# A change to a kernel

A Trainium2 kernel in raw Bass. Each change is traced through the code before it is run; then its result is given, and at the end why.

## The inputs

From the reference program:

~~~python
D_MODEL = 1024
BATCH = 1
SEQ = 512
DEPTH = 2
GRID_W = 64
CTX_LEN = 256
MIX_WIDTH = D_MODEL
NA_HEADS = 6
NA_HEAD_DIM = 64
NA_WIDTH = NA_HEADS * NA_HEAD_DIM
NA_WIN_H = 8
NA_WIN_W = 16
NA_QBLOCK = 16
NA_STRIP = NA_QBLOCK + NA_WIN_W
DIFF_HEADS = 4
DIFF_QK_DIM = 48
DIFF_V_DIM = 2 * DIFF_QK_DIM
DIFF_WIDTH = DIFF_HEADS * DIFF_V_DIM
DIFF_QBLOCK = 128
ROPE_BASE = 10000.0
CONV_WIDTH = MIX_WIDTH - NA_WIDTH - DIFF_WIDTH
CONV_TAPS = 31
COL_SPLITS = (NA_WIDTH, NA_WIDTH, DIFF_WIDTH, DIFF_WIDTH,
              NA_WIDTH, NA_WIDTH, DIFF_WIDTH, DIFF_WIDTH,
              CONV_WIDTH, CONV_WIDTH, CONV_WIDTH)
IN_COLS = 4 * NA_WIDTH + 4 * DIFF_WIDTH + 3 * CONV_WIDTH
EPS = 1e-6
NEG_INF = -1e30
CHUNK = 64
NORM_EPS = 1e-6
FFN_HALF = 0.5
D_FF = 2816
A_HEAD_DIM = 64
A_WIDTH = D_MODEL // 2
A_HEADS = A_WIDTH // A_HEAD_DIM
W_LORA = 64
A_LORA = 64
G_LORA = 128
GN_EPS = 64e-5
A_PROJ = 3 * A_WIDTH + W_LORA + A_LORA + G_LORA
B_WIDTH = D_MODEL // 2
B_BLOCKS = 8
def setup_inputs(seed=0):
    out = dict(first_inputs(seed))
    for name, value in second_inputs(seed + 1).items():
        if name != "x":
            out[name + "_2"] = value
    return out
def setup_inputs(seed=0):
    import zlib
    import numpy as np
    out = dict(_drawn_inputs(seed))
    spreads = {}
    factors = {'na_rpb': 8.0,
     'diff_lq1': 3.847,
     'diff_lk1': 3.18,
     'conv_b': 3.907,
     'conv_ln_b': 6.978,
     'l0_k_k_2': 34.151,
     'l0_k_a_2': 4.872,
     'l0_lnx_b_2': 5.23,
     'l0_gate_a_b_2': 8.0,
     'l0_gate_x_b_2': 8.0,
     'l0_ffn2_post_g_2': 3.397,
     'l1_ffn1_post_g_2': 3.596,
     'l1_ffn2_pre_g_2': 3.256,
     'l1_ffn2_post_g_2': 4.622,
     'l1_mix_post_g_2': 3.031}
    for name, (base, spread) in spreads.items():
        noise = np.random.default_rng([zlib.crc32(name.encode()), seed]).standard_normal(out[name].shape)
        drawn = base * np.exp(spread * noise) if base else spread * noise
        out[name] = __import__('jax').numpy.asarray(drawn.astype(out[name].dtype))
    for name, factor in factors.items():
        out[name] = (out[name] * factor).astype(out[name].dtype)
    return out
~~~

## The kernel

This version passes the check below. Parts that the changes do not touch are left out, as marked.

~~~python
import itertools
import math
from contextlib import ExitStack
import numpy as np
import concourse.bass as bass
from concourse import mybir
P = 128
D = 1024
DT = D // P
T = 512
TC = 256
TA = T + TC
# ... lines 13 to 16 left out
WIN_H, WIN_W = 8, 16
DF_HEADS, DF_QK = 4, 48
DF_V = 2 * DF_QK
# ... lines 20 to 29 left out
HD = 64
CH = 128
NCH = T // CH
LEVELS = [1, 2, 4, 8, 16, 32, 64]
SB_HEADS = 16
EPS = 1e-6
# ... lines 36 to 55 left out
    at, out = 0, {}
# ... lines 57 to 61 left out
CONSTS, N_CONST = {}, 0
# ... lines 63 to 111 left out
    def sig(self, name, *event, by=1):
        if name not in self.sems:
            self.sems[name] = self.new("s_" + name)
        self.count[name] = self.count.get(name, 0) + by
        self.latest = (self.sems[name], self.count[name])
        if event:
            self.value[event] = self.latest
        return self.sems[name], by
    def also(self, *event):
        self.value[event] = self.latest
    def at(self, *event):
        return self.value[event] if self.final else (None, 0)
    def last(self):
        return self.latest
# ... lines 126 to 128 left out
    def wait_ge(self, sem, value):
        if self.final and self.reached.get(id(sem), 0) < value:
            self.reached[id(sem)] = value
            self.e.wait_ge(sem, value)
class Mute:
    def then_inc(self, sem, by):
        return self
# ... lines 136 to 142 stand in the diff
    ALU = mybir.AluOpType
    ACT = mybir.ActivationFunctionType
    X_AXIS = mybir.AxisListType.X
    ADD, SUB, MUL, MAX = ALU.add, ALU.subtract, ALU.mult, ALU.max
    ctx = ExitStack()
    with ctx:
        def sb(name, shape, dtype=f32):
            return ctx.enter_context(nc.sbuf_tensor(name, shape, dtype))
        counts = Counts(lambda name: ctx.enter_context(nc.semaphore(name)))
        sig, also, at, last = counts.sig, counts.also, counts.at, counts.last
# ... lines 153 to 164 left out
        psum = ctx.enter_context(nc.psum_tensor("banks", [P, 4096], f32))
        banks = [psum[:, 512 * i:512 * i + 512] for i in range(8)]
        def C(name, rows=P):
# ... lines 168 to 173 left out
        class Area:
            made = 0
            def __init__(self, start=None):
                self.at = work_at if start is None else start
                self.end = (h_at + 4 * 2 * DT * TA) if start is not None and start < work_at else work_at + 4 * WORK
            def take(self, *shape, dtype=f32):
                Area.made += 1
                t = nc.alloc_sbuf_tensor_at(f"area{Area.made}", [P, *shape], dtype, offset=self.at)
                self.at += 4 * int(np.prod(shape))
                self.at += -self.at % 32
                assert self.at <= self.end, (self.at - self.end) / 4
                return t[tuple(slice(None) for _ in range(len(shape) + 1))]
# ... lines 186 to 195 left out
        mods, gs, gp, lam_cols = [], [], [], []
# ... lines 197 to 203 left out
        stat = small[:, 256:480]
# ... lines 205 to 208 left out
        def fence(q, e, who, where):
            e.drain().then_inc(*sig("fence_" + who, "fence", who, where))
# ... lines 211 to 231 left out
        def split_bufs(n):
            hi, lo = split_sb[slots[split_no[n]][0]]
# ... lines 234 to 252 left out
        def rest_of_weights(q, e, n, more=None, dve=False):
            while q.w <= ahead(n, more):
                m = q.w
                q.w += 1
                if order[m][2] and dve == ("ffn" in order[m][0]):
                    hi, lo = split_bufs(m)
# ... lines 259 to 265 left out
        def mm(e, out, lhsT, rhs, first, stop):
            return e.matmul(out, lhsT, rhs, start=first, stop=stop, skip_group_check=True)
# ... lines 268 to 271 left out
        def turned(e, out, in_):
            k = in_.shape[0]
            return e.transpose(out, in_, ident[0:k, 0:k])
        class Groups:
            made = turns = 0
        eps = const[:, CONSTS["eps"][0]:CONSTS["eps"][0] + 1]
        class Squares:
# ... lines 279 to 286 left out
            def square(self, q, e, s, j, src):
# ... lines 288 to 333 left out
            def root(self, q, e, s):
# ... lines 335 to 341 left out
        class Norm:
# ... lines 343 to 362 left out
            def act(self, q, e):
                for s in range(len(spans(self.total))):
                    for i, j, c0, c1 in self.each(s):
                        q.wait_ge(*at(self.tag, "full", i))
                        e.activation(h_hi[:, j, c0:c1], self.full[i % 3][:, 0:c1 - c0], ACT.Identity,
                                     bias=self.shift(j, s)).then_inc(*sig("h_hi", self.tag, "hi", i))
# ... lines 369 to 383 left out
            def lo(self, q, e, i):
                s, j = i // DT, i % DT
                c0, c1 = spans(self.total)[s]
                q.wait_ge(*at(self.tag, "hi", i))
                e.scalar_tensor_tensor(h_lo[:, j, c0:c1], self.full[i % 3][:, 0:c1 - c0], self.shift(j, s),
                                       h_hi[:, j, c0:c1].bitcast(f32), ADD, SUB).then_inc(
                    *sig("h_lo", self.tag, "lo", i))
            def pool(self, q, e, first, lead):
                if self.squares.on_pe:
                    return
                for s in range(len(spans(self.total))):
                    for j in range(1, DT - 1):
                        self.squares.added(q, e, s, j)
                    rest_of_weights(q, e, first, lead - 1)
# ... lines 398 to 422 left out
            def pool(self, q, e):
                for j in range(1, DT - 1):
                    self.squares.added(q, e, 0, j)
# ... lines 426 to 482 left out
            def pool(self, q, e, first, lead):
                rest_of_weights(q, e, first, lead - 1)
                if self.unscaled:
                    self.norm.pool(q, e)
                    rest_of_weights(q, e, first + lead + 1, 0)
# ... lines 488 to 631 left out
            def pool(self, q, e):
                for n in self.p.pieces:
                    rest_of_weights(q, e, n)
        class ProjectOut:
# ... lines 636 to 648 left out
            def steps(self, q, e):
                steps = list(self.lead)
# ... lines 651 to 705 left out
            def pool(self, q, e):
                for m in range(DT):
                    for n, _ in self.names[m]:
                        rest_of_weights(q, e, n)
                    if self.final and 1 < m:
                        for s in range(len(spans(self.total))):
                            self.squares.added(q, e, s, m - 1)
            def finished(self):
                return "projected", self.group(DT - 1, len(spans(self.total)) - 1)
        class Split:
            def __init__(self, tag, tiles):
                self.tag, self.tiles = tag, tiles
            def hi(self, q, e, i):
                hi, lo, src = self.tiles[i]
# ... lines 720 to 723 left out
            def lo(self, q, e, name, i):
                hi, lo, src = self.tiles[i]
                q.wait_ge(*at(self.tag, "z hi", i))
                e.tensor_tensor(lo, src, hi.bitcast(f32), SUB).then_inc(*sig(name, self.tag, "z lo", i))
# ... lines 728 to 730 left out
            def pool(self, q, e):
                for i in range(0, len(self.tiles), 2):
                    self.lo(q, e, "z_lo_pool", i)
# ... lines 734 to 816 left out
            def pool(self, q, e):
                for project, out in self.halves:
                    for n in project.pieces:
                        rest_of_weights(q, e, n)
                    out.pool(q, e)
# ... lines 822 to 934 left out
        class NaStage:
            KEYS = (0, GRID_W, 3 * GRID_W, 4 * GRID_W)
# ... lines 937 to 958 left out
            def st(self, k):
                return stat[:, 16 * (k % 4):16 * (k % 4) + 16]
# ... lines 961 to 984 left out
            def scores_pe(self, q, e, k):
# ... lines 986 to 988 left out
                for part in range(2):
                    for i in range(2):
                        h = slice(64 * i, 64 * i + 64)
                        if b < 4:
                            keys = (T, TA) if part else (self.KEYS[b], self.KEYS[b] + 256)
                            queries = slice(b * P, (b + 1) * P)
                        else:
                            keys, queries = (T, TA), slice(T + part * P, T + (part + 1) * P)
# ... lines 997 to 1057 left out
            def exp_act(self, q, e, k):
                p, b = self.steps[k]
                st = self.st(k)
                for i in range(2):
# ... lines 1062 to 1065 left out
                    for u in range(2):
# ... lines 1067 to 1069 left out
                        e.activation(s[:, c], src[:, c], ACT.Exp, bias=st[:, n:n + 1],
                                     accum_out=st[:, 8 + 2 * i + u:9 + 2 * i + u]).then_inc(
# ... lines 1072 to 1090 left out
            def max_dve(self, q, e, k):
                p, b = self.steps[k]
                st = self.st(k)
# ... lines 1094 to 1096 left out
                for i in range(2):
# ... lines 1098 to 1108 left out
                    else:
                        e.reduce_max(st[:, 2 * i:2 * i + 2], bank.rearrange("p (u n) -> p u n", u=2), X_AXIS).then_inc(
                            *sig("softmax"))
                        q.wait_ge(*last())
                        e.tensor_scalar(st[:, 4 + 2 * i:6 + 2 * i], st[:, 2 * i:2 * i + 2], -1.0, None, MUL).then_inc(
                            *sig("softmax", self.tag, "max", k, i))
            def sums_dve(self, q, e, k):
                p, b = self.steps[k]
                st = self.st(k)
                q.wait_ge(*at(self.tag, "exp", k, 0))
                q.wait_ge(*at(self.tag, "exp", k, 1))
                if b < 4:
                    both = st[:, 8:12].rearrange("p (i u) -> p i u", i=2)
                    e.tensor_tensor(st[:, 0:2], both[:, :, 0], both[:, :, 1], ADD).then_inc(*sig("softmax"))
                    q.wait_ge(*last())
                    e.reciprocal(st[:, 12:14], st[:, 0:2]).then_inc(*sig("softmax"))
                else:
                    e.reciprocal(st[:, 12:16], st[:, 8:12]).then_inc(*sig("softmax"))
                also(self.tag, "one over", k)
            def diag_pool(self, q, e, k):
                p, b = self.steps[k]
                st = self.st(k)
# ... lines 1131 to 1133 left out
                for n in range(2 if b < 4 else 4):
                    at4 = 2 * n if b < 4 else n
                    e.tensor_scalar(self.diag[k % 3][:, at4, :], ident, st[:, 12 + n:13 + n], None, MUL).then_inc(
# ... lines 1137 to 1151 left out
            def fetch_bias(self, q, e, p):
                if p == 2:
                    q.wait_ge(*at(self.tag, "max", self.steps.index((0, 3)), 1))
                e.dma_start(self.bias[p % 2].rearrange("p i b n -> p (i b n)"), ins[f"rpb{self.l}"][p]).then_inc(
                    *sig(f"rpb{p % 2}", self.tag, "bias", p, by=16))
            def pool(self, q, e):
                for p in range(2):
                    q.wait_ge(*at(self.norm.tag, "lo", (len(spans(TA))) * DT - 1))
                    self.fetch_bias(q, e, p)
                for project in (self.k_of, self.v_of.p, self.g_of, self.q_of):
                    for n in project.pieces:
                        rest_of_weights(q, e, n)
                for k in range(self.n):
                    self.diag_pool(q, e, k)
                    if k == self.steps.index((0, 3)):
                        self.fetch_bias(q, e, 2)
        class LateStage:
            def __init__(self, l, total, place, mix, norm, mod):
# ... lines 1170 to 1181 left out
                self.k_of = Project(names(2), P, norm, TA)
                self.v_of = ToTokens(Project(names(3), P, norm, TA), self.v, self.raw)
                self.q_of = Project(names(6), P, norm, total)
                self.g_of = Project(names(7), DF_V, norm, total)
# ... lines 1186 to 1196 stand in the diff
                self.starts = {0: PAD, T: PAD + T + PAD}
                self.n_y = T if total == T else CONV_OUT
            def conv_parts(self):
                for i, project in enumerate(self.conv_of):
                    for m, s, c0, c1, u, bank in project.each():
                        yield project, 3 * i + m, m, s, c0, c1, u, bank
            def conv_act(self, q, e):
                k = 0
                for project, m, piece, s, c0, c1, u, bank in self.conv_parts():
# ... lines 1206 to 1213 left out
                    if m >= 4:
                        q.wait_ge(*at("projected", u))
                        e.activation(self.mix[:, 3 + m, c0:c1], bank, ACT.Silu).then_inc(
# ... lines 1217 to 1260 left out
            def rope_act(self, q, e, project, name, dst):
                which = {(m, s): i for i, m, s in self.rotated(project)}
                scale = DF_QK ** -0.5 if name == "q" else 1.0
                if name == "k":
                    q.wait_ge(*at(self.tag, "glu", 2 * len(spans(self.total)) - 1))
                else:
                    for t in self.v_of.all_turns()[-2:]:
                        q.wait_ge(*at("turned", t))
                for m, s, c0, c1, u, bank in project.each():
                    round_weights(q, e, project.pieces[m])
                    q.wait_ge(*at("projected", u))
                    if c0 >= T:
                        e.activation(dst[:, m, c0:c1], bank, ACT.Copy, scale=scale).then_inc(
                            *sig("evicted_act", "evicted", u))
                    else:
# ... lines 1276 to 1279 left out
                        e.activation(self.raw[i % 2], bank, ACT.Copy, scale=scale).then_inc(
# ... lines 1281 to 1291 left out
            def rope_pool(self, q, e, project, name, dst):
                for n in project.pieces:
                    rest_of_weights(q, e, n)
                    for i, m, s in self.rotated(project):
# ... lines 1296 to 1303 left out
                        e.tensor_tensor(d, d, self.tmp[i % 2], ADD).then_inc(
                            *sig("rope", self.tag, name, "rope", i))
            def keys(self, k):
                return TC if self.steps[k][1] >= 4 else TA
            def scores(self, k):
# ... lines 1309 to 1314 stand in the diff
                self.mod_pe(q, e, 1)
                self.rope_pe(q, e, self.k_of, "k")
                self.v_of.pe(q, e)
# ... lines 1318 to 1327 left out
                for s, *_ in self.ln_parts():
                    q.wait_ge(*at(self.tag, "ln root", s))
                q.wait_ge(*at(self.tag, "q", "sin", 3))
# ... lines 1331 to 1341 stand in the diff
                        self.scores_pe(q, e, k + 1)
                    drain(q, e, k - self.n)
            def mod_pe(self, q, e, n):
                if self.mod is not None:
                    self.mod.turn_pe(q, e, banks[7], n)
            def mod_dve(self, q, e, n):
                if self.mod is not None:
                    self.mod.third_dve(q, e, n)
            def scores_pe(self, q, e, k):
                h_, i = self.steps[k]
                c = slice(i * P, (i + 1) * P)
                s = self.scores(k)
                if k >= 2:
                    q.wait_ge(*at(self.tag, "exp", k - 2, 1))
                local = self.keys(k) == TA
                for parts in zip((512, 0, 256), (256, 512, 0)) if local else ((0, 0),):
                    for w, a in enumerate(parts):
                        if w and local and a == 0:
                            q.wait_ge(*at(self.tag, "s shared", k))
                        r, keys = slice(64 * w, 64 * w + 64), a - 256 if a else T
                        t = mm(e, s[:, w, a:a + 256], self.qd[r, h_, c], self.kd[r, h_, keys:keys + 256], True, True)
                        if w == 0 and a == 512:
                            t.then_inc(*sig("diff_shared", self.tag, "s shared", k))
                t.then_inc(*sig("diff_scores", self.tag, "s", k))
# ... lines 1366 to 1384 stand in the diff
                for half in range(n // 4 + 1):
                    q.wait_ge(*at(self.tag, "copied", k, half))
# ... lines 1387 to 1402 stand in the diff
                for i in (2, 3):
                    q.wait_ge(*at(self.tag, "k", "rot", i))
                    q.wait_ge(*at(self.tag, "k", "cos", i))
                self.v_of.act(q, e)
                self.rope_act(q, e, self.q_of, "q", self.qd)
                for g, (m, s, c0, c1, u, bank) in enumerate(self.g_of.each()):
                    round_weights(q, e, self.g_of.pieces[m])
                    q.wait_ge(*at("projected", u))
                    e.activation(self.mix[0:96, 3 + m, c0:c1], bank, ACT.Silu).then_inc(
                        *sig("evicted_act", "evicted", u))
# ... lines 1413 to 1453 stand in the diff
                    for m in range(2):
                        yy, uu = self.y[:, m, 0:self.n_y], self.u[:, m, k:k + self.n_y]
                        w = col(f"conv_w{self.l}", m * TAPS + k)
                        if k == 0:
                            e.tensor_scalar(yy, uu, w, col(f"conv_b{self.l}", m), MUL, ADD).then_inc(
                                *sig("taps", self.tag, "tap", m, 0))
                        else:
                            q.wait_ge(*at(self.tag, "tap", m, k - 1))
                            e.scalar_tensor_tensor(yy, uu, w, yy, MUL, ADD).then_inc(*sig("taps", self.tag, "tap", m, k))
                        yield
            def dve(self, q, e, drain):
                self.conv_dve(q, e)
                taps = self.taps(q, e)
                for _ in range(self.taps_at[0]):
                    next(taps, None)
                self.mod_dve(q, e, 1)
                for _ in range(self.taps_at[1]):
                    next(taps, None)
                some = lambda n: lambda i: [next(taps, None) for _ in range(n)]
# ... lines 1473 to 1475 left out
                self.rope_dve(q, e, self.q_of, "q", some(self.taps_at[4]))
                for _ in taps:
                    pass
# ... lines 1479 to 1512 stand in the diff
                e.reduce_max(st[:, 2:4], self.scores(k)[:, :, 0:self.keys(k)], X_AXIS, negate=True).then_inc(
                    *sig("softmax", self.tag, "max", k))
            def combine_dve(self, q, e, k):
# ... lines 1516 to 1528 stand in the diff
                self.rope_pool(q, e, self.k_of, "k", self.kd)
                self.v_of.pool(q, e)
# ... lines 1531 to 1536 stand in the diff
            def ln_squares(self, s, w):
                return [self.ln_sq[m][:, 0:w] if s == 0 else self.ln_sq[1][:, m * TC:m * TC + w] for m in range(2)]
            def ln_root(self, s, w):
                return self.ln_sq[s][:, 0:w]
            def ln_pe(self, q, e, g):
                for s, c0, c1, w, a in self.ln_parts():
                    if g == self.ln_at["mean"]:
# ... lines 1544 to 1549 left out
                        t.then_inc(*sig("ln_mm", self.tag, "ln mean", s))
                    if g == self.ln_at["sum"][s]:
                        q.wait_ge(*at(self.tag, "ln centred", s, 1))
                        for m in range(2):
                            q.wait_ge(*at(self.tag, "ln square", s, m))
                            mm(e, banks[4 + s][:, 0:w], ones, self.ln_squares(s, w)[m], m == 0, m == 1).then_inc(
                                *sig("ln_mm", self.tag, "ln sum", s, m))
            def ln_act(self, q, e, g):
                eps = const[:, CONSTS["eps"][0]:CONSTS["eps"][0] + 1]
                for s, c0, c1, w, a in self.ln_parts():
                    if g == self.ln_at["root"][s]:
# ... lines 1561 to 1564 left out
                        e.activation(rs, banks[4 + s][:, 0:w], ACT.Ln, scale=1.0 / CONV_W, bias=eps).then_inc(
                            *sig("ln_act"))
                        q.wait_ge(*last())
                        e.activation(rs, rs, ACT.Exp, scale=-0.5).then_inc(*sig("ln_act", self.tag, "ln root", s))
                    if g == self.ln_at["square"][s]:
                        for m in range(2):
# ... lines 1571 to 1573 left out
                            e.activation(self.ln_squares(s, w)[m], self.y[:, m, a:a + w], ACT.Square).then_inc(
# ... lines 1575 to 1577 left out
            def ln_silu(self, q, e):
                for s, c0, c1, w, a in self.ln_parts():
                    for m in range(2):
                        yy = self.y[:, m, a:a + w]
                        q.wait_ge(*at(self.tag, "ln scaled", s, m))
                        e.activation(yy, yy, ACT.Silu, bias=col(f"ln_b{self.l}", m)).then_inc(
                            *sig("ln_act", self.tag, "ln silu", s, m))
            def ln_dve(self, q, e):
                for s, c0, c1, w, a in self.ln_parts():
                    q.wait_ge(*at(self.tag, "ln mean", s))
                    for m in range(2):
                        yy = self.y[:, m, a:a + w]
                        e.scalar_tensor_tensor(yy, banks[4 + s][:, 0:w], -1.0 / CONV_W, yy, MUL, ADD).then_inc(
                            *sig("ln_dve", self.tag, "ln centred", s, m))
                for s, c0, c1, w, a in self.ln_parts():
                    q.wait_ge(*at(self.tag, "ln root", s))
# ... lines 1594 to 1605 left out
        class FirstLayer:
            LAST, EARLY = 6, (0, 1, 2, 3, 4, 5, 7, 8)
            def __init__(self, l, total, x_event, mod):
                self.l, self.total, self.mod, self.tag = l, total, mod, f"layer{l}"
                base = Area(mod_end)
                mix = base.take(9, TA)
                self.norm = Norm(self.tag, TA, lambda j, s: gs[l][:, j, s:s + 1], lambda j, s: mods[l][:, j, s:s + 1],
                                 x_event, Area(mod_end + 4 * 3 * TA), on_pe=l > 0)
                if l == 0:
                    first = Area(h_at)
                    here, there = [first.take(2 * D) for _ in range(6)], Area(base.at)
# ... lines 1617 to 1619 left out
                self.na = NaStage(l, total, Area(base.at), mix, self.norm, mod_l)
                self.late = LateStage(l, total, Area(base.at), mix, self.norm, mod_l)
                if l == 0:
# ... lines 1623 to 1635 stand in the diff
                                      z, total, y, self.add.squares, self.split.ready,
                                      lead=[(0, k) for k in self.EARLY] + [(1, k) for k in self.EARLY[:W_OUT_K[0]]])
                self.first, self.LEAD = self.na.k_of.pieces[0], 2
# ... lines 1639 to 1645 left out
            def begin_dve(self, q, e):
                self.mod.begin_dve(q, e)
                q.wait_ge(*at("scale", 0))
                self.norm.dve(q, e)
            def pe(self, q, e):
                if self.l:
                    self.norm.pe(q, e)
                self.na.pe(q, e)
                fence(q, e, "pe", self.tag + " na")
                steps = self.out.steps(q, e)
# ... lines 1656 to 1664 stand in the diff
                self.na.act(q, e)
                fence(q, e, "act", self.tag + " na")
                late, out_piece = self.late, self.out.names[0][0][0]
# ... lines 1668 to 1674 stand in the diff
                        for i in self.EARLY[2 * k + 2:2 * k + 4]:
                            hi(i)
                late.act(q, e, out_piece, drain)
                hi(self.LAST)
                self.out.act(q, e)
            def dve(self, q, e):
# ... lines 1681 to 1687 stand in the diff
                self.out.dve(q, e)
            def pool(self, q, e):
                if self.l:
# ... lines 1691 to 1698 stand in the diff
            def __init__(self, tag, w_name, z, parts, gain, lead):
                self.split = Split(tag, [(*part, tile) for part, tile in zip(parts, z)])
                self.add = AddNormed(tag, T, lambda j, s: col(gain, j), y_sb, Area(post_at))
                self.out = ProjectOut(tag, lambda m: [(w_name, m, 8)], parts, T, y_sb, self.add.squares, self.split.ready,
                                      lead=lead)
                self.first = piece_no[w_name, 0]
        class EvenMixer:
            RING = 6
            LEAD = 4
            NORM_AT = {1: "mean", 3: "var", 5: "gate"}
# ... lines 1709 to 1812 left out
            def bank_free(self, q, *key):
# ... lines 1814 to 1820 left out
                keys, i = list(of), of[key] - n
# ... lines 1822 to 1856 left out
            def pe(self, q, e):
# ... lines 1858 to 1875 left out
                steps, done = self.out.out.steps(q, e), NCH - 1
# ... lines 1877 to 2110 left out
            def early_act(self, q, e, i):
# ... lines 2112 to 2119 left out
                if i in (9, 10):
                    for p in (0, 1) if i == 9 else (2, 3):
                        q.wait_ge(*at(self.tag, "made", "w", p))
                        e.activation(self.wt[:, p, :, 1:CH + 1], self.by_chunk(self.bank("w", p)), ACT.Sigmoid,
                                     bias=col("w0", p)).then_inc(*sig("rwkv_left_act", self.tag, "left", "w", p))
# ... lines 2125 to 2136 left out
            def decay_act(self, q, e, p):
# ... lines 2138 to 2143 left out
                for c in range(NCH):
                    e.activation(dec[:, c, :], self.wt[:, p, c, :], ACT.Exp, scale=-self.RATE,
                                 bias=self.tot[:, p, 2 * NCH + c:2 * NCH + c + 1]).then_inc(
                        *sig("rwkv_step", self.tag, "decay", p))
            def inverse_act(self, q, e, p):
# ... lines 2149 to 2152 left out
                for c in range(NCH):
                    e.activation(inv[:, c, :], self.wt[:, p, c, 1:CH + 1], ACT.Exp, scale=self.RATE,
                                 bias=self.tot[:, p, 3 * NCH + c:3 * NCH + c + 1]).then_inc(
# ... lines 2156 to 2203 left out
            def root_act(self, q, e, c):
                gn_eps = const[:, CONSTS["eps"][0] + 1:CONSTS["eps"][0] + 2]
                e.preload_act_table_set("natural_log_exp_and_others")
                q.wait_ge(*at(self.tag, "made", "var", c))
                e.activation(self.sa, self.bank("var", c), ACT.Ln, scale=1.0 / HD, bias=gn_eps).then_inc(
                    *sig("rwkv_left_act", self.tag, "left", "var", c))
                q.wait_ge(*last())
                e.activation(self.sa, self.sa, ACT.Exp, scale=-0.5).then_inc(*sig("rwkv_step", self.tag, "y rstd", c))
# ... lines 2212 to 2377 left out
            def masked_dve(self, q, e, c, kind, half):
                upper = C("upper").rearrange("p (a b) -> p a b", a=2)
                two = slice(2 * half, 2 * half + 2)
# ... lines 2381 to 2441 left out
                e.scalar_tensor_tensor(self.y_of(c), self.in_pairs(self.bank("mean", c)), -1.0 / HD, self.y_of(c), MUL,
                                       ADD).then_inc(*sig("rwkv_dve", self.tag, "left", "mean", c))
# ... lines 2444 to 2771 left out
            def pool(self, q, e):
                for n in self.qk_of.pieces:
                    rest_of_weights(q, e, n)
                self.v_of.pool(q, e)
                rest_of_weights(q, e, self.out.first)
                for n in range(SB_HEADS + 1):
                    if n < SB_HEADS:
                        for g, js in self.PARTS:
                            for j in js:
                                q.wait_ge(*at(self.tag, "softplus", n, g))
                                self.before(e, self.block(self.sp_t[n % 2], j)[:, 0:P]).then_inc(
                                    *sig("sb_masked", self.tag, "sp", n, j))
                    if n >= 1:
                        h = n - 1
                        for g, js in ((2, (2,)), (1, (1, 3)), (0, (0,))):
                            for j in js:
                                q.wait_ge(*at(self.tag, "weights", h, g))
                                self.before(e, self.block(self.a_t[h % 2], j)[:, 0:P]).then_inc(
                                    *sig("sb_masked", self.tag, "w", h, j))
                self.out.out.pool(q, e)
# ... lines 2792 to 2881 left out
        at, n = CONSTS[name]
# ... lines 2883 to 2893 left out
    put("eps", np.tile(np.array([[EPS, GN_EPS]], f), (P, 1)))
# ... lines 2895 to 2921 left out
        at = np.clip(q - WIN_W // 2, 0, GRID_W - WIN_W)
        ok = (k >= at) & (k < at + WIN_W)
        rows = np.broadcast_to(kr[None, :] - r[:, None] + WIN_H - 1, ok.shape)
# ... lines 2925 to 2933 left out
    def put(name, v, rows=P):
        at, n = COLUMNS[name]
# ... lines 2936 to 2951 left out
        for g, at in IN_PIECE.items():
# ... lines 2953 to 3005 left out
    at = 0
# ... lines 3007 to 3023 left out
~~~

## The check

Each version is built for the chip and then run in the instruction-level simulator with its race detector on. The run must end, and the outputs must be finite and agree with the reference within bounds. A version can fail by a data race, a semaphore race, a deadlock, NaN or inf, wrong values, a read of memory that it has not written, or a refusal by the build. The simulator fills memory that was never written with NaN and refuses most reads of bytes that still belong to an earlier tile. The race detector takes semaphore waits and drains, with what follows from them, as order. Queue order serves between TensorE's matmuls and transposes, except in the row-tile case below; on another engine it does not order a compute instruction's write after an earlier compute instruction's read, whatever the distance. It also counts as data races, when nothing orders them, two engines on one PSUM bank and 32-partition quadrant, reads included; two matmuls from different row tiles of one tiling mode into one bank and quadrant; and two Pool instructions in which different Q7 cores both read or both write the same 16 partitions, the cores being counted from each operand's start partition. A wait on an engine's compute instruction covers its earlier compute instructions. Most reads of SBUF or PSUM bytes last written under another tensor's name are refused, padding included.

## Change 1, to the kernel above

~~~diff
--- before.py
+++ after.py
@@ -136,7 +136,7 @@
     def matmul(self, *a, **k):
         return self
     transpose = activation = tensor_tensor = tensor_scalar = scalar_tensor_tensor = tensor_copy = matmul
-    memset = reciprocal = reduce_max = tensor_tensor_reduce = tensor_tensor_scan = affine_select = dma_start = drain = matmul
+    memset = reciprocal = reduce_max = reduce_sum = tensor_tensor_reduce = tensor_tensor_scan = affine_select = dma_start = drain = matmul
     preload_act_table_set = matmul
 def build(nc, ins, out_dram):
     f32, f32r = mybir.dt.float32, mybir.dt.float32r
@@ -1186,11 +1186,12 @@
                 place = Area(h_at)
                 self.p1, self.p2 = [place.take(TA) for _ in range(2)], [place.take(TA) for _ in range(2)]
                 self.pt = [place.take(TA) for _ in range(2)]
-                self.o_sb, self.o_sq = [place.take(DF_V) for _ in range(2)], place.take(DF_V)
+                two = total == TA
+                self.G = 3 if two else 2
+                self.o_m, self.o_sq = [place.take(self.G, DF_V) for _ in range(2)], place.take(self.G, DF_V)
                 self.h_end = place.at
                 self.steps = [(h_, i) for h_ in range(DF_HEADS) for i in range(total // P)]
                 self.n = len(self.steps)
-                two = total == TA
                 self.taps_at = (10, 6, 4, 2, 4) if two else (10, 6, 4, 4, 2)
                 self.ln_at = {"mean": 1, "square": (1, 3), "sum": (2, 4), "root": (2, 4), "silu": 6} if two else {
                     "mean": 0, "square": (0,), "sum": (1,), "root": (1,), "silu": 2}
@@ -1309,6 +1310,21 @@
                 return psum[:, 1536 * (k % 2):1536 * (k % 2) + 1536].rearrange("p (w n) -> p w n", w=2)
             def st(self, k):
                 return stat[:, 16 * (k % 4):16 * (k % 4) + 16]
+            def gst(self, g, i):
+                a = 64 + 32 * (g % 4) + 4 * i
+                return stat[:, a:a + self.G]
+            def sum1(self, k):
+                a = 64 + 32 * (k // self.G % 4) + k % self.G
+                return stat[:, a:a + 1]
+            def o_at(self, k):
+                return self.o_m[k // self.G % 2][:, k % self.G, :]
+            def whole(self, k):
+                return k if self.keys(k) == TA else self.whole(k - 1)
+            def last_of(self, g):
+                return g * self.G + self.G - 1
+            def closed(self, j, after):
+                g, rest = divmod(j - after, self.G)
+                return g if rest == self.G - 1 and 0 <= g < self.n // self.G else None
             def pe(self, q, e, drain):
                 for project in self.conv_of:
                     project.pe(q, e)
@@ -1331,11 +1347,11 @@
                 if self.mod is not None:
                     q.wait_ge(*at("mod third", 3))
                 self.scores_pe(q, e, 0)
-                for k in range(self.n + 4):
+                for k in range(self.n + 6):
+                    if self.closed(k, 6) is not None:
+                        self.back_pe(q, e, self.closed(k, 6))
                     if 3 <= k < self.n + 3:
                         self.values_pe(q, e, k - 3)
-                    if k >= 4:
-                        self.back_pe(q, e, k - 4)
                     if 2 <= k < self.n + 2:
                         self.turn_pe(q, e, k - 2)
                     if k + 1 < self.n:
@@ -1366,19 +1382,20 @@
             def turn_pe(self, q, e, k):
                 p = self.p1[k % 2]
                 q.wait_ge(*at(self.tag, "p", k))
-                if k >= 2:
-                    q.wait_ge(*at(self.tag, "fin", k - 2))
+                if self.keys(k) == TA:
+                    if k:
+                        q.wait_ge(*at(self.tag, "copied", self.whole(k - 1), 1))
+                    if k >= self.G + 3:
+                        q.wait_ge(*at(self.tag, "fin", (k - 3) // self.G - 1))
+                    for j in range(4):
+                        t = turned(e, banks[6][:, j * P:(j + 1) * P], p[:, (2 + j) * P:(3 + j) * P])
+                    t.then_inc(*sig("diff_turned", self.tag, "turned", k, 1))
                 if k:
                     q.wait_ge(*at(self.tag, "copied", k - 1, 0))
+                    q.wait_ge(*at(self.tag, "o", k - 1))
                 for j in range(2):
                     t = turned(e, banks[7][:, j * P:(j + 1) * P], p[:, j * P:(j + 1) * P])
                 t.then_inc(*sig("diff_turned", self.tag, "turned", k, 0))
-                if self.keys(k) == TA:
-                    if k:
-                        q.wait_ge(*at(self.tag, "o", k - 1))
-                    for j in range(4):
-                        t = turned(e, banks[6][:, j * P:(j + 1) * P], p[:, (2 + j) * P:(3 + j) * P])
-                    t.then_inc(*sig("diff_turned", self.tag, "turned", k, 1))
             def values_pe(self, q, e, k):
                 h_, i = self.steps[k]
                 n = self.keys(k) // P
@@ -1387,16 +1404,17 @@
                 if k:
                     q.wait_ge(*at(self.tag, "o", k - 1))
                 for j in range(n):
-                    t = mm(e, banks[6][:, 0:DF_V], self.pt[k % 2][:, j * P:(j + 1) * P],
+                    t = mm(e, banks[7][:, TC:TC + DF_V], self.pt[k % 2][:, j * P:(j + 1) * P],
                            self.v[:, 4 + j if j < 2 else j - 2, h_ * DF_V:(h_ + 1) * DF_V], j == 0, j == n - 1)
                 t.then_inc(*sig("diff_values", self.tag, "values", k))
-            def back_pe(self, q, e, k):
-                q.wait_ge(*at(self.tag, "normed", k))
-                if k + 1 < self.n:
-                    q.wait_ge(*at(self.tag, "copied", k + 1, 0))
-                if k:
-                    q.wait_ge(*at(self.tag, "fin", k - 1))
-                turned(e, banks[7][0:DF_V, 0:P], self.o_sb[k % 2]).then_inc(*sig("diff_back", self.tag, "back", k))
+            def back_pe(self, q, e, g):
+                q.wait_ge(*at(self.tag, "normed", g))
+                q.wait_ge(*at(self.tag, "copied", self.whole(min(self.last_of(g) + 3, self.n - 1)), 1))
+                if g:
+                    q.wait_ge(*at(self.tag, "fin", g - 1))
+                for n in range(self.G):
+                    t = turned(e, banks[6][0:DF_V, n * P:(n + 1) * P], self.o_m[g % 2][:, n, :])
+                t.then_inc(*sig("diff_back", self.tag, "back", g))
             def act(self, q, e, out_piece, drain):
                 self.conv_act(q, e)
                 self.rope_act(q, e, self.k_of, "k", self.kd)
@@ -1413,41 +1431,45 @@
                     self.ln_act(q, e, g)
                 round_weights(q, e, out_piece)
                 e.preload_act_table_set("natural_log_exp_and_others")
-                for k in range(self.n + 3):
-                    if k >= 3:
-                        self.root_act(q, e, k - 3)
+                for k in range(self.n + 5):
+                    if self.closed(k, 5) is not None:
+                        self.root_act(q, e, self.closed(k, 5))
+                    if 3 <= k < self.n + 3:
+                        self.o_act(q, e, k - 3)
                     if 2 <= k < self.n + 2:
                         self.copy_act(q, e, k - 2)
                     if k < self.n:
                         self.exp_act(q, e, k)
                     drain(q, e, k - self.n)
-            def root_act(self, q, e, k):
-                st = self.st(k)
-                q.wait_ge(*at(self.tag, "o", k))
-                e.activation(self.o_sq, self.o_sb[k % 2], ACT.Square, accum_out=st[:, 9:10]).then_inc(*sig("diff_root"))
+            def o_act(self, q, e, k):
+                q.wait_ge(*at(self.tag, "values", k))
+                if k >= 2 * self.G:
+                    q.wait_ge(*at(self.tag, "back", k // self.G - 2))
+                e.activation(self.o_at(k), banks[7][:, TC:TC + DF_V], ACT.Copy).then_inc(*sig("diff_o", self.tag, "o", k))
+            def root_act(self, q, e, g):
+                root = self.gst(g, 3)
+                q.wait_ge(*at(self.tag, "o mean", g))
+                e.activation(root, self.gst(g, 2), ACT.Ln, scale=1.0 / DF_V).then_inc(*sig("diff_root"))
                 q.wait_ge(*last())
-                e.activation(st[:, 10:11], st[:, 9:10], ACT.Ln, scale=1.0 / DF_V, bias=eps).then_inc(*sig("diff_root"))
-                q.wait_ge(*last())
-                e.activation(st[:, 11:12], st[:, 10:11], ACT.Exp, scale=-0.5).then_inc(
-                    *sig("diff_root", self.tag, "o root", k))
+                e.activation(root, root, ACT.Exp, scale=-0.5).then_inc(*sig("diff_root", self.tag, "o root", g))
             def copy_act(self, q, e, k):
                 if k >= 2:
                     q.wait_ge(*at(self.tag, "values", k - 2))
-                q.wait_ge(*at(self.tag, "turned", k, 0))
-                e.activation(self.pt[k % 2][:, 0:TC], banks[7][:, 0:TC], ACT.Copy).then_inc(
-                    *sig("diff_copied", self.tag, "copied", k, 0))
                 if self.keys(k) == TA:
                     q.wait_ge(*at(self.tag, "turned", k, 1))
                     e.activation(self.pt[k % 2][:, TC:TA], banks[6], ACT.Copy).then_inc(
                         *sig("diff_copied", self.tag, "copied", k, 1))
+                q.wait_ge(*at(self.tag, "turned", k, 0))
+                e.activation(self.pt[k % 2][:, 0:TC], banks[7][:, 0:TC], ACT.Copy).then_inc(
+                    *sig("diff_copied", self.tag, "copied", k, 0))
             def exp_act(self, q, e, k):
                 st, n = self.st(k), self.keys(k)
                 q.wait_ge(*at(self.tag, "max", k))
                 if k >= 2:
-                    q.wait_ge(*at(self.tag, "turned", k - 2, self.keys(k - 2) // TA))
+                    q.wait_ge(*at(self.tag, "turned", k - 2, 0))
                 for w, p in enumerate((self.p1[k % 2], self.p2[k % 2])):
                     e.activation(p[:, 0:n], self.scores(k)[:, w, 0:n], ACT.Exp, bias=st[:, 2 + w:3 + w],
-                                 accum_out=st[:, 4 + w:5 + w]).then_inc(
+                                 accum_out=st[:, 4:5] if w else self.sum1(k)).then_inc(
                         *sig("diff_exp", self.tag, "exp", k, w))
             def taps(self, q, e):
                 for k in range(TAPS):
@@ -1479,34 +1501,30 @@
                 self.ln_dve(q, e)
                 self.mod_dve(q, e, 3)
                 self.ln_gated(q, e)
-                for k in range(self.n + 4):
-                    if 3 <= k < self.n + 3:
-                        self.o_dve(q, e, k - 3)
-                    if k >= 4:
-                        self.fin_dve(q, e, k - 4)
+                for k in range(self.n + 6):
+                    if self.closed(k, 6) is not None:
+                        self.fin_dve(q, e, self.closed(k, 6))
                     if k < self.n:
                         self.max_dve(q, e, k)
                     if 1 <= k <= self.n:
                         self.combine_dve(q, e, k - 1)
-                    if 3 <= k < self.n + 3:
-                        self.norm_dve(q, e, k - 3)
+                    if self.closed(k, 4) is not None:
+                        self.mean_dve(q, e, self.closed(k, 4))
                     drain(q, e, k - self.n)
-            def o_dve(self, q, e, k):
-                q.wait_ge(*at(self.tag, "values", k))
-                if k >= 2:
-                    q.wait_ge(*at(self.tag, "back", k - 2))
-                e.tensor_scalar(self.o_sb[k % 2], banks[6][:, 0:DF_V], self.st(k)[:, 6:7], None, MUL).then_inc(
-                    *sig("diff_o", self.tag, "o", k))
-            def norm_dve(self, q, e, k):
-                o = self.o_sb[k % 2]
-                q.wait_ge(*at(self.tag, "o root", k))
-                e.tensor_scalar(o, o, self.st(k)[:, 11:12], None, MUL).then_inc(*sig("diff_o", self.tag, "normed", k))
-            def fin_dve(self, q, e, k):
-                h_, i = self.steps[k]
-                m = self.mix[0:DF_V, 3 + h_, i * P:(i + 1) * P]
-                q.wait_ge(*at(self.tag, "back", k))
-                e.scalar_tensor_tensor(m, banks[7][0:DF_V, 0:P], lam_cols[self.l][0:DF_V, 0:1], m, MUL, MUL).then_inc(
-                    *sig("diff_fin", self.tag, "fin", k))
+            def mean_dve(self, q, e, g):
+                s1, total = self.gst(g, 0), self.gst(g, 2)
+                q.wait_ge(*at(self.tag, "exp", self.last_of(g), 1))
+                e.scalar_tensor_tensor(total, s1, DF_V * EPS, s1, MUL, MUL).then_inc(*sig("softmax"))
+                q.wait_ge(*at(self.tag, "o square", g))
+                e.reduce_sum(self.gst(g, 1), self.o_sq, X_AXIS).then_inc(*sig("softmax", self.tag, "o read", g))
+                q.wait_ge(*last())
+                e.tensor_tensor(total, total, self.gst(g, 1), ADD).then_inc(*sig("softmax", self.tag, "o mean", g))
+            def fin_dve(self, q, e, g):
+                h_, i = self.steps[g * self.G]
+                m = self.mix[0:DF_V, 3 + h_, i * P:(i + self.G) * P]
+                q.wait_ge(*at(self.tag, "back", g))
+                e.scalar_tensor_tensor(m, banks[6][0:DF_V, 0:self.G * P], lam_cols[self.l][0:DF_V, 0:1], m, MUL,
+                                       MUL).then_inc(*sig("diff_fin", self.tag, "fin", g))
             def max_dve(self, q, e, k):
                 st = self.st(k)
                 q.wait_ge(*at(self.tag, "s", k))
@@ -1516,13 +1534,13 @@
                 st, n = self.st(k), self.keys(k)
                 p1, p2 = self.p1[k % 2][:, 0:n], self.p2[k % 2][:, 0:n]
                 q.wait_ge(*at(self.tag, "exp", k, 1))
-                e.reciprocal(st[:, 6:8], st[:, 4:6]).then_inc(*sig("softmax"))
+                e.reciprocal(st[:, 5:6], st[:, 4:5]).then_inc(*sig("softmax"))
                 q.wait_ge(*last())
-                e.scalar_tensor_tensor(st[:, 8:9], st[:, 4:5], lam_cols[self.l][:, 3:4], st[:, 7:8], MUL, MUL).then_inc(
+                e.scalar_tensor_tensor(st[:, 8:9], self.sum1(k), lam_cols[self.l][:, 3:4], st[:, 5:6], MUL, MUL).then_inc(
                     *sig("softmax"))
                 q.wait_ge(*last())
                 e.scalar_tensor_tensor(p1, p2, st[:, 8:9], p1, MUL, ADD).then_inc(*sig("softmax", self.tag, "p", k))
-            def pool(self, q, e, out_piece):
+            def pool(self, q, e, out_piece, drain):
                 for project in self.conv_of:
                     for n in project.pieces:
                         rest_of_weights(q, e, n)
@@ -1531,6 +1549,24 @@
                 self.rope_pool(q, e, self.q_of, "q", self.qd)
                 for n in self.g_of.pieces + [out_piece]:
                     rest_of_weights(q, e, n)
+                for g in range(self.n // self.G):
+                    if g == self.n // self.G - 1:
+                        drain(q, e, -1)
+                    self.squares_pool(q, e, g)
+                    if g == self.n // self.G - 2:
+                        drain(q, e, -2)
+                    self.norm_pool(q, e, g)
+            def squares_pool(self, q, e, g):
+                o = self.o_m[g % 2]
+                q.wait_ge(*at(self.tag, "o", self.last_of(g)))
+                if g:
+                    q.wait_ge(*at(self.tag, "o read", g - 1))
+                e.tensor_tensor(self.o_sq, o, o, MUL).then_inc(*sig("diff_pool", self.tag, "o square", g))
+            def norm_pool(self, q, e, g):
+                o = self.o_m[g % 2]
+                root = self.gst(g, 3).rearrange("p (n a) -> p n a", a=1).broadcast_to((P, self.G, DF_V))
+                q.wait_ge(*at(self.tag, "o root", g))
+                e.tensor_tensor(o, o, root, MUL).then_inc(*sig("diff_pool", self.tag, "normed", g))
             def ln_parts(self):
                 for s, (c0, c1) in enumerate(spans(self.total)):
                     yield s, c0, c1, c1 - c0, 0 if c0 == 0 else T + PAD
@@ -1623,13 +1659,14 @@
                     mod.spread([self.na.k_of, self.na.v_of.p, self.na.g_of, self.na.q_of] + self.late.conv_of +
                                [self.late.k_of, self.late.v_of.p, self.late.q_of, self.late.g_of])
                 rows = [P] * 3 + [96] * 4 + [P] * 2
-                m_hi = Area(self.late.h_end).take(9, total, dtype=f32r)
+                m_hi = Area(self.late.h_end).take(8, total, dtype=f32r)
                 conv, y = Area(self.late.conv_at).take(8, total, dtype=f32r), Area(base.at).take(DT, total)
                 place = Area(self.late.v_at)
                 self.add = AddNormed(self.tag, total, lambda j, s: gp[l][:, j, s:s + 1], y, Area(h_at), place)
-                m_lo = [conv[:, i, :] for i in range(8)]
+                m_hi, m_lo = [m_hi[:, i, :] for i in range(8)], [conv[:, i, :] for i in range(8)]
+                m_hi.insert(self.LAST, place.take(total, dtype=f32r))
                 m_lo.insert(self.LAST, place.take(total, dtype=f32r))
-                z = [(m_hi[0:r, i, :], m_lo[i][0:r, :]) for i, r in enumerate(rows)]
+                z = [(m_hi[i][0:r, :], m_lo[i][0:r, :]) for i, r in enumerate(rows)]
                 self.split = Split(self.tag, [(*z[i], mix[0:r, i, 0:total]) for i, r in enumerate(rows)])
                 self.out = ProjectOut(self.tag, lambda m: [(f"w_out{l}", 2 * m, W_OUT_K[0]),
                                                            (f"w_out{l}", 2 * m + 1, W_OUT_K[1])],
@@ -1656,9 +1693,8 @@
                 def drain(q, e, k):
                     if k == 1:
                         q.wait_ge(*at(self.late.tag, "exp", self.late.n - 1, 1))
-                    if k in (1, 2):
-                        for _ in range(3):
-                            next(steps)
+                    for _ in range((0, 2, 3, 1, 2)[k] if 0 <= k < 5 else 0):
+                        next(steps)
                 self.late.pe(q, e, drain)
                 self.out.pe(q, e, steps)
             def act(self, q, e):
@@ -1668,7 +1704,7 @@
                 def hi(i):
                     q.wait_ge(*at(late.tag, "ln gated"))
                     if 3 <= i < 7:
-                        q.wait_ge(*at(late.tag, "fin", (i - 2) * (late.n // DF_HEADS) - 1))
+                        q.wait_ge(*at(late.tag, "fin", (i - 2) * (late.n // DF_HEADS // late.G) - 1))
                     self.split.hi(q, e, i)
                 def drain(q, e, k):
                     if k >= -1:
@@ -1681,7 +1717,7 @@
                 self.na.dve(q, e)
                 fence(q, e, "dve", self.tag + " na")
                 def drain(q, e, k):
-                    if k >= 0:
+                    if 0 <= k < 4:
                         self.split.lo(q, e, "z_lo_dve", self.EARLY[2 * k + 1])
                 self.late.dve(q, e, drain)
                 self.split.lo(q, e, "z_lo_dve", self.LAST)
@@ -1691,8 +1727,12 @@
                     q.wait_ge(*at(*self.norm.x_event(1, DT - 1)))
                 self.na.pool(q, e)
                 fence(q, e, "pool", self.tag + " na")
-                self.late.pool(q, e, self.out.names[0][0][0])
-                for i in self.EARLY[::2]:
+                early = list(self.EARLY[::2])
+                def drain(q, e, k):
+                    for _ in range((2, 1)[k] if k >= -2 else 0):
+                        self.split.lo(q, e, "z_lo_pool", early.pop(0))
+                self.late.pool(q, e, self.out.names[0][0][0], drain)
+                for i in early:
                     self.split.lo(q, e, "z_lo_pool", i)
                 self.out.pool(q, e)
         class OutOfMixer:
~~~

### Trace

1. Hunks in order.
 - `Mute` gains `reduce_sum`.
 - `o_sb` becomes two `o_m` tiles of [G, 96], and `o_sq` grows to [G, 96]. G is 3 when total is 768 (n=24) and 2 when total is 512 (n=16), so both layers have 8 groups.
 - New `stat` columns from 64 on, with helpers `whole`, `last_of`, `closed`.
 - PE: back-transposes per group into bank 6; values move to bank 7 columns 256:352; the two halves of `turn_pe` swap.
 - ACT: `o_act` evicts values, `root_act` runs per group, the copies swap, and the first exp sum goes to `sum1`.
 - DVE: `o_dve` and `norm_dve` go; `mean_dve` and a grouped `fin_dve` come.
 - Pool: `squares_pool`, `norm_pool` and a drain.
 - `m_hi` becomes 8 tiles plus one in `place`. The PE drain is retimed; `hi` on ACT and the DVE drain are only adjusted to the groups and the longer loop, and Pool's drain is new.

2. Arithmetic. The removed path scaled o by 1/s1 and applied rsqrt(mean + eps). Now o stays unscaled: `total, s1, DF_V * EPS, s1, MUL, MUL` gives 96·eps·s1², `reduce_sum` adds Σo², and Ln with scale 1/96 then Exp with -0.5 gives 1/sqrt(mean(o²)+eps·s1²). Times o, that equals the old result. `combine_dve` still forms s1·lam/s2 after reciprocal st[5]. The dropped Ln bias is in the s1² term. The values agree.

3. Space in the h area: p1, p2 and pt take 6·768 = 4608 words and the o tiles 3·288 = 864, so h_end is at 5472. Eight `m_hi` tiles of 768 add 6144, giving 11616 of 2·8·768 = 12288. Nine would give 12384, which explains the eight. The ninth `m_hi` goes to `place` at `v_at`; AddNormed's takes and the layout beyond v are left out. It is written by `hi(LAST)`, which waits for fin (6-2)·2-1 = 7, hence back 7, hence every `values_pe` read of v. Whether 768 more words there reach a live tile cannot be formed from the printed lines.

4. Stat columns: the highest is 64+96+12+2 = 174, below 224. Within a group, i = 0..3 start at offsets 0, 4, 8, 12, each at most 3 wide: disjoint. Reuse is after four groups. Does exp(k) overwrite `sum1` before mean(g-4) reads it? exp(k) waits on max(k); mean(g-4) sits at DVE trip gG-3G+3, before max(gG), and that wait covers earlier DVE work. For column 3, root(g+4) waits on mean(g+4), which follows square(g+4), issued on Pool after norm(g). Closed. Other users of columns 64 on, if any, lie in left-out lines; the `na` fences precede this phase.

5. Bank 7. PE trip t runs back, values(t-3), turn(t-2), scores(t+1). values(k) waits for copied(k,0) and o(k-1), the two outstanding ACT reads. turn(k) waits for copied(k-1,0) and o(k-1), where o(k-1) reads the values issued just before. Does the group's first matmul disturb the turned data? The Trainium skill's PSUM page says a first matmul clears written-bits and not data, and the values matmuls are consecutive, so no transpose falls inside the group. Columns end at 352 of 512.

6. Bank 6. Before turn(k) at trip k+2, the backs issued satisfy gG+G+5 ≤ k+2, so the latest is (k-3)//G-1, exactly the quoted fin. For k=6, G=3 that is fin 0, with back 0 at trip 8. In the other direction, back(g) at trip gG+G+5 follows turns up to last_of(g)+3, and waits on `whole(min(self.last_of(g) + 3, self.n - 1))`. For group 7 of layer 0, whole(23) is 21, which has a half 1. Fin(g-1) is awaited too. No collision remains.

7. p and pt buffers. exp(k) waits for turned(k-2,0), now the last signal of `turn_pe`, so both halves' reads of p1 are done. copy(k) waits for values(k-2) before either half is written. values(k) waits on half 0 and, for six key tiles, half 1.

8. The o tiles. ACT writes `o_m[g%2]` after back(g-2). Pool squares wait for o(last_of g). norm writes in place: queue order would not order that write after the square's read, but root(g) waits on "o mean", which follows "o square" g. `o_sq` is rewritten only after "o read" g-1. back waits on normed. All Pool operands are SBUF and start at partition 0, so its cores keep to their own partitions. The root operand is a step-0 broadcast over SBUF, and `reduce_sum` is fp32 on VectorE. `fin_dve` has one PSUM tensor and matching [96, G·128] shapes.

9. Loop ends. Layer 0, group 7: mean at trip 27, root at 28, back and fin at 29; the ranges are 30, 29 and 30 trips. Layer 1: mean 19, root 20, back and fin 21; ranges 22, 21, 22. Early trips: divmod(-1, G) gives g=-1, so `closed` yields None. Each group is emitted once.

10. Steady-state deadlock, G=2, the tighter case. o(2g+4) is at ACT trip 2g+7 and waits for back(g) at the start of PE trip 2g+7. That back needs copied(2g+4,1) from ACT trip 2g+6 and normed(g), from root(g) at ACT 2g+6 and mean(g) at DVE 2g+5. mean needs square(g), after o(2g+1) at ACT 2g+4. Every edge points backwards. With G=3 the back is at 3g+8 and o at 3g+9.

11. Tail, layer 1 (n=16). Pool: squares(6), lo 0 and 2, norm(6), lo 4, squares(7), norm(7), lo 7.
 - lo 0 and 2 need hi at ACT 15 and 16; neither needs norm(6).
 - ACT 17 does hi 4 and 5; hi 5 waits for fin 5, at DVE 17 after back 5 at PE 17, whose norm(5) precedes squares(6).
 - PE 18 takes the third to fifth steps. lo 4 follows norm(6), from root(6) at ACT 18 and mean(6) at DVE 17, so not on later PE work.
 - DVE lo takes 1, 3, 5, 8 at trips 16 to 19, each a trip after its hi.
 - PE 20 takes two more steps; lo 7 follows norm(7), from root(7) at ACT 20 and mean(7) at DVE 19, which needs only back(6) at PE 19. Back(7) is PE 21, later, and not needed.
 
 Layer 0: lo 7 needs root(7) at ACT 28, mean(7) at DVE 27 and back(6) at PE 26, all before PE 28 stalls.

12. Do steps seven and eight need weights rounded only after the loop? They use tiles 7 and 8, while ACT names only `round_weights(q, e, out_piece)` before the loop, and `out.act` comes after `hi(LAST)`, which waits for back 7. If rounding stopped at out_piece and these tiles lay in the second piece, PE would hang. The body of `round_weights`, `ahead` and W_OUT_K are left out. The printed lead lists all EARLY tiles for m=0 and only the first piece for m=1, consistent with rounding at least two pieces ahead, which would cover it. The step generator's banks are also unseen; the exp(n-1) wait still precedes the first step. No printed line shows a failure.

13. Semaphores: `diff_o` is now raised only by ACT, `diff_pool` only by Pool, `diff_root` only by ACT, `softmax` only by DVE. Each is counted on one queue. `hi` waits on fin (i-2)·2-1, groups 1, 3, 5, 7, the last group of each head.

14. Weighing: no fault follows from printed lines. The riskiest new access is the back-transpose into bank 6, shared with the turned keys; the `whole(...)` copied wait and the fin wait in `turn_pe` close it. Residual doubt lies in the rounding lead of the second output piece and the extra tile in `place`. The forecast is a pass.

Verdict before the run: it passes the check (chance of passing: 82 in 100).

### Result

The version passed the check. It also gave the right result on a Trainium2 chip.

## Why change 1 passed

A near version deadlocked:

~~~text
DeadlockException: Deadlock detected!
simulate(): machine quiescent with 41 timeline(s) still parked — deadlock:
  core 0 I-19067: parked on SemWait { wait: SyncWait { sync_type: semaphore, id: 133, ant_name: Some("s_diff_back"), wait_mode: sem_ge_imm, wait_value: Some(15), wait_reg: None }, receive_overhead_ns: 7 }
  core 0 I-23763: parked on SemWait { wait: SyncWait { sync_type: semaphore, id: 147, ant_name: Some("s_softmax"), wait_mode: sem_ge_imm, wait_value: Some(415), wait_reg: None }, receive_overhead_ns: 8 }
[cut]
~~~

From that version to this one:

~~~diff
--- before.py
+++ after.py
@@ -1551,6 +1551,9 @@
                     rest_of_weights(q, e, n)
                 for g in range(self.n // self.G):
+                    if g == self.n // self.G - 1:
+                        drain(q, e, -1)
                     self.squares_pool(q, e, g)
-                    drain(q, e, g - self.n // self.G)
+                    if g == self.n // self.G - 2:
+                        drain(q, e, -2)
                     self.norm_pool(q, e, g)
             def squares_pool(self, q, e, g):
@@ -1691,5 +1694,5 @@
                     if k == 1:
                         q.wait_ge(*at(self.late.tag, "exp", self.late.n - 1, 1))
-                    for _ in range((0, 2, 3, 3, 2)[k] if 0 <= k < 5 else 0):
+                    for _ in range((0, 2, 3, 1, 2)[k] if 0 <= k < 5 else 0):
                         next(steps)
                 self.late.pe(q, e, drain)
@@ -1727,7 +1730,6 @@
                 early = list(self.EARLY[::2])
                 def drain(q, e, k):
-                    if k == -2:
-                        for _ in range(2):
-                            self.split.lo(q, e, "z_lo_pool", early.pop(0))
+                    for _ in range((2, 1)[k] if k >= -2 else 0):
+                        self.split.lo(q, e, "z_lo_pool", early.pop(0))
                 self.late.pool(q, e, self.out.names[0][0][0], drain)
                 for i in early:
~~~

The most fragile place is the tail, where Pool's low halves, PE's output steps and the last groups wait on each other. Take the layer with n=16, G=2. PE trip 18 runs the third to fifth steps; the fifth takes tile 4.

In the near version Pool drained only at `k == -2`, taking tiles 0 and 2, so tile 4's `lo` came after `norm_pool` of group 7. That norm needs root 7, which needs `mean_dve` of group 7 at DVE trip 19. In that trip `fin_dve` of group 6 comes first and waits for `back_pe` of group 6, which PE issues only at trip 19, behind the stalled step. That closes a cycle.

The message fits: `diff_back` rises once per group, eight in the first layer, so 15 is group 6 of the second. The parked instruction is likely `fin_dve`. The `s_softmax` wait is likely for group 7's mean; its count 415 cannot be formed from the printed lines.

The passing version calls `drain(q, e, -1)` before `squares_pool` of group 7. Tile 4 then follows only `norm_pool` of group 6: root at ACT trip 18, mean at DVE trip 17. Tile 7 still follows norm 7, but its step is at PE trip 20, after back 6. Cutting 3 to 1 at trip 19 alone is not run. The deciding rule, that each engine's queue stops at an unmet wait, comes from the code and the message.

The trace in hindsight. The forecast was right. Step 11 decided it: it put `lo` 4 after norm(6), the fifth step at PE 18 and back(6) at PE 19, which is the order the near version broke. Step 12 rested on the left-out bodies of `round_weights` and `ahead`, and step 3 on the left-out layout beyond `v_at`. The pass settles both doubts for this version: the seventh and eighth steps do not hang, and the extra tile in `place` harms no output. Step 11 did not ask what would happen with tile 4 one group later, where the margin is a single norm.

To carry over. When work of one stage is drained into the tail of another, write for each early-issued step the trip of every producer on every queue, including what stands ahead of that producer in its own queue. Here `fin_dve` ahead of `mean_dve` closed the cycle.
